# A change to a kernel

A Trainium2 kernel in Tile. Each change is traced through the code before it is run; then its result is given, and at the end why.

## The inputs

From the reference program:

~~~python
D_MODEL = 1024
BATCH = 1
SEQ = 512
DEPTH = 2
CHUNK = 64
Q_BLOCK = 128
N_A_LAYERS = DEPTH // 2
N_B_LAYERS = DEPTH - N_A_LAYERS
A_HEADS = 8
A_HEAD_DIM = D_MODEL // (2 * A_HEADS)
B_HEADS = 16
B_HEAD_DIM = D_MODEL // B_HEADS
LEFT_CHUNKS = 8
BAND_CHUNKS = LEFT_CHUNKS + 1
MAX_REL_DIST = 256
D_FF = -(-8 * D_MODEL // (3 * 256)) * 256
ROPE_THETA = 10000.0
LN_EPS = 1e-5
SUBLN_EPS = 1e-5
DEEPNORM_ALPHA = (2 * DEPTH) ** 0.25
DEEPNORM_BETA = (8 * DEPTH) ** -0.25
DEPTH_2 = 1
D_MIX = D_MODEL
D_A = D_MIX // 2
D_B = D_MIX - D_A
A_HEADS_2 = 4
A_BLOCK = 128
A_HEAD_DIM_2 = D_A // A_HEADS_2
B_HEADS_2 = 4
B_DK = D_B // 2
B_DV = D_B
B_HEAD_K = B_DK // B_HEADS_2
B_HEAD_V = B_DV // B_HEADS_2
B_GATE_RANK = 16
B_GATE_TAU = 16.0
D_FF_2 = 4 * D_MODEL
D_IN = 2 * D_A + 2 * B_DK + 2 * B_DV + B_GATE_RANK
EPS = 1e-6
_drawn_inputs = setup_inputs
def setup_inputs(seed=0):
    out = dict(first_inputs(seed))
    for name, value in second_inputs(seed + 1).items():
        if name != "x":
            out[name + "_2"] = value
    return out
def setup_inputs(seed=0):
    import zlib
    import numpy as np
    out = dict(_drawn_inputs(seed))
    spreads = {}
    factors = {'a_subln_g': 6.804,
     'b_rel_bias': 5.287,
     'gmlp_ln_g_2': 10.06,
     'gmlp_ln_b_2': 24.146,
     'gla_out_g_2': 2.927,
     'gmlp_bs_2': 3.905,
     'gmlp_out_g_2': 3.164}
    for name, (base, spread) in spreads.items():
        noise = np.random.default_rng([zlib.crc32(name.encode()), seed]).standard_normal(out[name].shape)
        drawn = base * np.exp(spread * noise) if base else spread * noise
        out[name] = __import__('jax').numpy.asarray(drawn.astype(out[name].dtype))
    for name, factor in factors.items():
        out[name] = (out[name] * factor).astype(out[name].dtype)
    return out
~~~

## The kernel

This version passes the check below.

~~~python
import math
from contextlib import ExitStack
import numpy as np
import concourse.bass as bass
import concourse.tile as tile
from concourse import mybir
from concourse._compat import with_exitstack
F32 = mybir.dt.float32
F32R = mybir.dt.float32r
AF = mybir.ActivationFunctionType
OP = mybir.AluOpType
AX = mybir.AxisListType
PE, SP = mybir.EngineType.PE, mybir.EngineType.SP
PSUM = bass.MemoryType.PSUM
S, D = 512, 1024
NT = S // 128
KT = D // 128
FF, FF2 = 2816, 4096
ALPHA = 4 ** 0.25
LAMBDA_INIT = 0.8 - 0.6 * math.exp(-0.3 * 0)
NEG = float(np.finfo(np.float32).min)
EPS_LN, EPS_2 = 1e-5, 1e-6
A_ORDER = (0, 8, 1, 2, 3, 9, 4, 5, 10, 6, 7, 11)
B_ORDER = A_ORDER
A_RATE, B_RATE = 3.7, 2.15
def _rope():
    inv = np.float32(10000.0) ** (-np.arange(0, 64, 2, dtype=np.float32) / np.float32(64))
    ang = inv[:, None].astype(np.float32) * np.arange(S, dtype=np.float32)[None, :]
    c, s = np.cos(ang).astype(np.float32), np.sin(ang).astype(np.float32)
    return np.concatenate([c, c, c, c]), np.concatenate([-s, s, -s, s])
class Weights:
    def __init__(self, nc, raw, pairs, specs, n_raw, n_pairs):
        self.nc, self.raw, self.pairs, self.specs = nc, raw, pairs, specs
        self.n_raw, self.n_pairs = n_raw, n_pairs
        self.loaded, self.split, self.released = 0, 0, 0
        self.r, self.p, self.extra = {}, {}, set()
    def load(self):
        i = self.loaded
        src, (a, b), n = self.specs[i]
        t = self.raw.tile([128, 1024], F32, name="wraw")
        v = t[:, :a * b].rearrange("p (a b) -> p a b", a=a)
        if n is not None:
            self.nc.gpsimd.memset(t[:, :a * b], 0.0)
            v = v[:, :, :n]
        self.nc.sync.dma_start(v, src)
        self.r[i] = t
        self.loaded += 1
    def _split(self, pool, steps=1):
        i = self.split
        while self.loaded <= i:
            self.load()
        _, (a, b), _ = self.specs[i]
        t = self.r.pop(i)
        hi = pool.tile([128, 1024], F32R, name="whi")
        lo = pool.tile([128, 1024], F32R, name="wlo")
        n = a * b // steps
        for s in range(steps):
            sl = slice(s * n, (s + 1) * n)
            self.nc.scalar.activation(hi[:, sl], t[:, sl], AF.Copy)
            self.nc.vector.tensor_tensor(lo[:, sl], t[:, sl], hi[:, sl].bitcast(F32), op=OP.subtract)
        self.p[i] = tuple(w[:, :a * b].rearrange("p (a b) -> p a b", a=a) for w in (hi, lo))
        self.split += 1
    def ahead(self, pool, n):
        for _ in range(n):
            self.extra.add(self.split)
            self._split(pool)
    def fill(self, steps=0):
        end = len(self.specs)
        if steps:
            return self._split(self.pairs, steps)
        while self.split < min(self.released + self.n_pairs + len(self.extra), end):
            self._split(self.pairs)
        while self.loaded < min(self.split + self.n_raw, end):
            self.load()
    def get(self, i):
        return self.p[i]
    def done(self, i):
        del self.p[i]
        assert i == self.released, (i, self.released)
        self.extra.discard(i)
        self.released += 1
        self.fill()
@with_exitstack
def body(ctx, tc, ins, out, stop=None, dbg=None):
    nc = tc.nc
    ts = lambda i: slice(i * 128, (i + 1) * 128)
    def bcast(src, n):
        return bass.AP(tensor=src.tensor, offset=src.offset, ap=[[0, 128], [1, n]])
    def cols(w, r0, nk, c0, n):
        ld = w.shape[-1]
        return bass.AP(tensor=w.tensor, offset=w.offset + r0 * ld + c0, ap=[[ld, 128], [128 * ld, nk], [1, n]])
    specs, at = [], {}
    def spec(key, w, r0, nk, c0, n, pad=None):
        at[key] = len(specs)
        specs.append((cols(w, r0, nk, c0, n), (nk, pad or n), n if pad else None))
    def rows(key, w, n):
        for k in range(n):
            spec((key, k), w, 128 * k, 1, 0, D)
    wqkv = ins["a_w_qkv"]
    for n in A_ORDER:
        if n < 8:
            spec(("aq", n), wqkv, 0, 8, 128 * n, 128)
            spec(("ak", n), wqkv, 0, 8, 1024 + 128 * n, 128)
        else:
            for s in range(2):
                spec(("av", n - 8, s), wqkv, 512 * s, 4, 2048 + 256 * (n - 8), 256)
    rows("awo", ins["a_w_o"], 8)
    def ffn_specs(l):
        w = ins["ffn_w_in"][l]
        for f in range(22):
            spec(("fg", l, f), w, 0, 8, 128 * f, 128)
            spec(("fu", l, f), w, 0, 8, FF + 128 * f, 128)
        rows(("fo", l), ins["ffn_w_out"][l], 22)
    ffn_specs(0)
    wkv, wq = ins["kv_w"], ins["b_w_q"]
    for n in B_ORDER:
        if n < 8:
            spec(("bq", n), wq, 0, 8, 128 * n, 128)
            spec(("bk", n), wkv, 0, 8, 128 * n, 128)
        else:
            for s in range(2):
                spec(("bv", n - 8, s), wkv, 512 * s, 4, 1024 + 256 * (n - 8), 256)
    rows("bwo", ins["b_w_o"], 8)
    ffn_specs(1)
    win = ins["w_in_2"]
    for n, c0 in (("zq", 1024), ("zk", 1280)):
        for f in range(2):
            spec((n, f), win, 0, 8, c0 + 128 * f, 128)
    spec("zlr", win, 0, 8, 2560, 16, 128)
    for n, c0 in (("zvb", 1536), ("zg", 2048), ("zv", 512), ("zu", 0)):
        for s in range(4):
            spec((n, s), win, 256 * s, 2, c0, 512)
    for k in (4, 5, 6, 7, 0, 1, 2, 3):
        spec(("wo2", k), ins["w_out_2"], 128 * k, 1, 0, D)
    for f in range(32):
        spec(("f1", f), ins["w_ff1_2"], 0, 8, 128 * f, 128)
    rows("f2", ins["w_ff2_2"], 32)
    const = ctx.enter_context(tc.tile_pool(name="const", bufs=1))
    raw = ctx.enter_context(tc.tile_pool(name="raw", bufs=3))
    pairs = ctx.enter_context(tc.tile_pool(name="pairs", bufs=5))
    small = ctx.enter_context(tc.tile_pool(name="small", bufs=4))
    psum = ctx.enter_context(tc.tile_pool(name="psum", bufs=8, space=PSUM))
    ctx.enter_context(tc.manual_schedule(engines={PE, SP}))
    x = [const.tile([128, D], F32, name=f"x{t}") for t in range(NT)]
    xh = const.tile([128, KT, S], F32R, name="xh")
    xl = const.tile([128, KT, S], F32R, name="xl")
    W = Weights(nc, raw, pairs, specs, 3, 5)
    def load_x(t):
        nc.sync.dma_start(x[t], ins["x"][0, ts(t), :])
    load_x(0)
    load_x(1)
    W.load()
    W.load()
    load_x(2)
    load_x(3)
    ident = const.tile([128, 128], F32, name="ident")
    nc.gpsimd.memset(ident, 1.0)
    nc.gpsimd.affine_select(ident, ident, pattern=[[-1, 128]], compare_op=OP.is_equal, fill=0.0, base=0,
                            channel_multiplier=1)
    ones = const.tile([128, 1], F32, name="ones")
    nc.vector.memset(ones, 1.0)
    mhalf = const.tile([128, 8], F32, name="mhalf")
    nc.vector.memset(mhalf, -0.5)
    gb = const.tile([128, 2, D], F32, name="gb")
    def rsqrt(r, v, scale, eps):
        n = v.shape[-1]
        u = small.tile([128, 8], F32, name="rs_in")
        nc.vector.tensor_scalar(u[:, :n], v, scale, eps, op0=OP.mult, op1=OP.add)
        nc.gpsimd.tensor_tensor(r, u[:, :n], mhalf[:, :n], op=OP.pow)
    def passes(ps, lhs, rhs, first, last, lsel, rsel):
        for n, (a, b) in enumerate(((0, 0), (0, 1), (1, 0))):
            nc.tensor.matmul(ps, lhs[a][lsel], rhs[b][rsel], start=first and n == 0, stop=last and n == 2)
    def bank(*shape):
        return psum.tile([128, *(shape or (512,))], F32, name="ps")
    def load_gb(g, b=None):
        nc.sync.dma_start(gb[:, 0], bcast(g, D))
        if b is not None:
            nc.sync.dma_start(gb[:, 1], bcast(b, D))
    def transposed(t, y=None):
        y = x[t] if y is None else y
        for c in range(2):
            p = bank(4, 128)
            for k in range(4):
                nc.tensor.transpose(p[:, k, :], y[:, ts(4 * c + k)], ident)
            hi, lo = (w[:, 4 * c:4 * c + 4, ts(t)] for w in (xh, xl))
            nc.scalar.activation(hi, p, AF.Copy)
            nc.vector.tensor_tensor(lo, p, hi.bitcast(F32), op=OP.subtract)
    def layer_norm(t, banks):
        st = small.tile([128, 8], F32, name="ln_st")
        for c in range(2):
            y = x[t][:, c * 512:(c + 1) * 512]
            nc.vector.scalar_tensor_tensor(y, y, ALPHA, banks[c], op0=OP.mult, op1=OP.add, accum_out=st[:, c:c + 1])
        nc.vector.tensor_scalar(st[:, 2:3], st[:, 0:1], st[:, 1:2], -1.0 / D, op0=OP.add, op1=OP.mult)
        for c in range(2):
            y = x[t][:, c * 512:(c + 1) * 512]
            nc.scalar.activation(banks[c], y, AF.Square, bias=st[:, 2:3], accum_out=st[:, 3 + c:4 + c])
        for c in range(2):
            sl = slice(c * 512, (c + 1) * 512)
            y = x[t][:, sl]
            nc.vector.scalar_tensor_tensor(y, y, st[:, 2:3], gb[:, 0, sl], op0=OP.add, op1=OP.mult)
        nc.vector.tensor_scalar(st[:, 5:6], st[:, 3:4], st[:, 4:5], 1.0 / D, op0=OP.add, op1=OP.mult)
        rsqrt(st[:, 6:7], st[:, 5:6], 1.0, EPS_LN)
        for c in range(2):
            sl = slice(c * 512, (c + 1) * 512)
            y = x[t][:, sl]
            nc.vector.scalar_tensor_tensor(y, y, st[:, 6:7], gb[:, 1, sl], op0=OP.mult, op1=OP.add)
    todo = {}
    def later(slot, f, *a):
        todo.setdefault(slot, []).append((f, a))
    def run_slots(stream=(), quota=None):
        stream, spent = list(stream), 0.0
        for slot in range(max(todo) + 1):
            units = []
            while stream and spent < quota(slot):
                cost, f = stream.pop(0)
                spent += cost
                units.append(f)
            parts = todo.get(slot, [])
            for n in range(max(len(parts), len(units))):
                if n < len(parts):
                    f, a = parts[n]
                    f(*a)
                if n < len(units):
                    units[n]()
        for _, f in stream:
            f()
        todo.clear()
    class Out:
        def __init__(self, key, order, operand):
            self.key, self.order, self.operand = key, list(order), operand
            self.banks, self.act = {}, {}
        def __call__(self, k, t):
            if t not in self.banks:
                self.banks[t] = [bank(), bank()]
            if k not in self.act:
                self.act[k] = self.operand(k)
            w = W.get(at[self.key, k])
            act = self.act[k]
            first, last = k == self.order[0], k == self.order[-1]
            for n, (a, b) in enumerate(((0, 0), (0, 1), (1, 0))):
                for c in range(2):
                    nc.tensor.matmul(self.banks[t][c], act[a][:, ts(t)], w[b][:, 0, c * 512:(c + 1) * 512],
                                     start=first and n == 0, stop=last and n == 2)
        def done(self, k):
            W.done(at[self.key, k])
    def out_phase(o, finish, after, tail, extra):
        head = o.order[:-tail]
        for n, k in enumerate(head):
            if extra and n == len(head) - W.n_pairs:
                W.ahead(*extra)
            for t in range(NT):
                o(k, t)
            o.done(k)
        for t in range(NT):
            for n, k in enumerate(o.order[-tail:]):
                o(k, t)
                if t == NT - 1:
                    o.done(k)
                if t >= 2 and n == tail // 2 - 1:
                    after(t - 2)
            finish(t, o.banks[t])
    def out_last(o, finish, after, early):
        for t in range(3):
            for n, k in enumerate(o.order[4:]):
                o(k, t)
                if t == 2 and n == 1:
                    after(0)
            finish(t, o.banks[t])
        ks = o.order if early == 3 else o.order[4:]
        for n, k in enumerate(ks):
            o(k, 3)
            o.done(k)
            if n == (2 if early == 3 else 1):
                after(1)
            if n == 6:
                after(2)
        finish(3, o.banks[3])
    def in_tiles(keys, evac, lead=0, tails=()):
        def run(key, p, a, b):
            w = W.get(at[key])
            for k in range(KT):
                passes(p[:, a:b], w, (xh, xl), k == 0, k == KT - 1, (slice(None), k), (slice(None), k, slice(a, b)))
        early = [bank() for _ in keys[:lead]]
        for n, key in enumerate(keys[:lead]):
            run(key, early[n], 0, 256)
            if n < len(tails):
                for f in tails[n]:
                    f()
        for n, key in enumerate(keys):
            p = early[n] if n < lead else bank()
            run(key, p, 256 if n < lead else 0, 512)
            W.done(at[key])
            evac(n, p)
    def part_project(key, state, part):
        if part == 0:
            state[key] = bank()
        p, w = state[key], W.get(at[key])
        for k in range(2 * part, 2 * part + 2):
            passes(p, w, (xh, xl), k == 0, k == KT - 1, (slice(None), k), (slice(None), k))
        if part == 3:
            W.done(at[key])
            return state.pop(key)
    def part_values(name, g, t, s, p):
        w = W.get(at[name, g, s])
        for k in range(4 * s, 4 * s + 4):
            passes(p, (xh, xl), w, k == 0, k == KT - 1, (slice(None), k, ts(t)), (slice(None), k % 4))
        if t == NT - 1:
            W.done(at[name, g, s])
    def projections(order, project, values):
        stream = []
        for n in order[1:]:
            if n < 8:
                stream += [(1.3, lambda n=n, w=w, c=c: project(n, w, c)) for w in range(2) for c in range(4)]
            else:
                stream += [(1.3, lambda g=n - 8, t=t, c=c: values(g, t, c)) for t in range(NT) for c in range(2)]
        return stream
    def attention_a(oT, wo):
        with ExitStack() as es:
            pool = lambda name, bufs, **kw: es.enter_context(tc.tile_pool(name=name, bufs=bufs, **kw))
            persist, work = pool("a_const", 1), pool("a_work", 2)
            cs = persist.tile([128, 2, S], F32, name="cs")
            lp = persist.tile([128, 4, 64], F32, name="lp")
            gcol = persist.tile([128, 1], F32, name="gcol")
            aT = tuple(persist.tile([128, 4, S], F32R, name=f"aT{q}") for q in "hl")
            lam = persist.tile([128, 4], F32, name="lam")
            def load_constants():
                nc.sync.dma_start(cs[:, 0], ins["rope_cos"])
                nc.sync.dma_start(cs[:, 1], ins["rope_sin"])
                nc.sync.dma_start(lp.rearrange("p a b -> p (a b)"), bcast(ins["a_lambda"], 256))
                nc.sync.dma_start(gcol, bass.AP(tensor=ins["a_subln_g"].tensor, offset=ins["a_subln_g"].offset,
                                                ap=[[1, 128], [1, 1]]))
            def constants():
                nc.vector.tensor_scalar(gcol, gcol, 1.0 - LAMBDA_INIT, None, op0=OP.mult)
                for m in range(2):
                    nc.vector.tensor_tensor(lp[:, 2 * m], lp[:, 2 * m], lp[:, 2 * m + 1], op=OP.mult)
                    nc.vector.tensor_reduce(lam[:, m:m + 1], lp[:, 2 * m], axis=AX.X, op=OP.add)
                nc.scalar.activation(lam[:, 0:2], lam[:, 0:2], AF.Exp)
                nc.vector.tensor_tensor(lam[:, 2:3], lam[:, 0:1], lam[:, 1:2], op=OP.subtract)
                nc.vector.tensor_scalar(lam[:, 3:4], lam[:, 2:3], LAMBDA_INIT, None, op0=OP.add)
                for a in aT:
                    nc.vector.memset(a[:, 3, 256:384].bitcast(F32), 0.0)
            qk, V, state = {}, {}, {}
            def rope(h, which, p):
                q, qs = x[3][:, :S], x[3][:, S:]
                r = work.tile([128, S], F32, name="r")
                nc.scalar.activation(q, p, AF.Copy)
                nc.vector.tensor_tensor(r, p, cs[:, 0], op=OP.mult)
                for g in range(4):
                    nc.scalar.dma_start(qs[32 * g:32 * g + 32], q[32 * (g ^ 1):32 * (g ^ 1) + 32])
                nc.gpsimd.tensor_tensor(qs, qs, cs[:, 1], op=OP.mult)
                nc.gpsimd.tensor_tensor(r, r, qs, op=OP.add)
                hi = work.tile([128, S], F32R, name=f"qkh{which}")
                lo = work.tile([128, S], F32R, name=f"qkl{which}")
                sc = 0.125 if which == 0 else 1.0
                nc.scalar.activation(hi, r, AF.Copy, scale=sc)
                nc.vector.scalar_tensor_tensor(lo, r, sc, hi.bitcast(F32), op0=OP.mult, op1=OP.subtract)
                qk[h, which] = (hi, lo)
            def project(h, which, part):
                p = part_project(("aq" if which == 0 else "ak", h), state, part)
                if p is not None:
                    rope(h, which, p)
            def values(g, t, c):
                if t == 0 and c == 0:
                    V[g] = tuple(work.tile([128, NT, 256], F32R, name=f"v{q}") for q in "hl")
                if t % 2 == 0 and c == 0:
                    state["v"] = bank(2, 256)
                p = state["v"]
                part_values("av", g, t, c, p[:, t % 2])
                if t % 2 == 1 and c == 1:
                    hi, lo = (v[:, t - 1:t + 1] for v in V[g])
                    nc.scalar.activation(hi, p, AF.Copy)
                    nc.vector.tensor_tensor(lo, p, hi.bitcast(F32), op=OP.subtract)
            soft = {}
            def scores(h, i):
                n = 128 * (i + 1)
                N = max(256, n)
                st = small.tile([128, 8], F32, name="a_st")
                e = x[(4 * h + i) % 3].rearrange("p (m k) -> p m k", m=2)
                ps = [bank(), bank()]
                for a, b in ((0, 0), (0, 1), (1, 0)):
                    for m in range(2):
                        sl = slice(64 * m, 64 * m + 64)
                        nc.tensor.matmul(ps[m][:, :N], qk[h, 0][a][sl, ts(i)], qk[h, 1][b][sl, :N],
                                         start=(a, b) == (0, 0), stop=a == 1)
                for m in range(2):
                    p = ps[m]
                    nc.vector.memset(p[0:64, n - 64:n], NEG)
                    nc.vector.tensor_reduce(st[:, m:m + 1], p[:, :n], axis=AX.X, op=OP.max, negate=True)
                    nc.scalar.activation(e[:, m, :n], p[:, :n], AF.Exp, bias=st[:, m:m + 1],
                                         accum_out=st[:, 2 + m:3 + m])
                nc.vector.reciprocal(st[:, 4:6], st[:, 2:4])
                nc.vector.tensor_tensor(st[:, 6:7], st[:, 5:6], lam[:, 3:4], op=OP.mult)
                nc.scalar.activation(e[:, 1, :n], e[:, 1, :n], AF.Copy, scale=st[:, 6:7])
                nc.vector.scalar_tensor_tensor(e[:, 0, :n], e[:, 0, :n], st[:, 4:5], e[:, 1, :n],
                                               op0=OP.mult, op1=OP.subtract)
                soft[h, i] = e
            def transposes(h, i):
                e = soft.pop((h, i))
                p = bank(4, 128)
                for j in range(i + 1):
                    nc.tensor.transpose(p[:, j], e[:, 0, ts(j)], ident)
                hi, lo = (a[:, 0:i + 1, ts(i)] for a in aT)
                nc.scalar.activation(hi, p[:, :i + 1], AF.Copy)
                nc.vector.tensor_tensor(lo, p[:, :i + 1], hi.bitcast(F32), op=OP.subtract)
            o_, ss = {}, {}
            def values_product(h):
                p = bank()
                for j in range(NT):
                    q0 = min(128 * j, 256)
                    passes(p[:, q0:], V[h // 2], aT, j == 0, j == NT - 1,
                           (slice(None), j, slice(128 * (h % 2), 128 * (h % 2) + 128)),
                           (slice(None), j, slice(q0, S)))
                o = work.tile([128, S], F32, name="a_o")
                sq = work.tile([128, S], F32, name="a_sq", bufs=1)
                nc.scalar.activation(o, p, AF.Copy)
                nc.scalar.activation(sq, o, AF.Square)
                o_[h] = (o, sq)
            def norm_sums(h):
                p = bank()
                for i in range(NT):
                    nc.tensor.matmul(p[:, i:i + 1], o_[h][1][:, ts(i)], ones, start=True, stop=True)
                r = small.tile([128, 4], F32, name="a_r")
                rsqrt(r, p[:, 0:4], 1.0 / 128, EPS_LN)
                ss[h] = r
            def norm_apply(h):
                p, o = bank(), o_[h][0]
                for i in range(NT):
                    nc.tensor.transpose(p[:, ts(i)], ss[h][:, i:i + 1].to_broadcast([128, 128]), ident)
                nc.vector.scalar_tensor_tensor(o, p, gcol, o, op0=OP.mult, op1=OP.mult)
                hi, lo = (w[:, h] for w in oT)
                nc.scalar.activation(hi, o, AF.Copy)
                nc.vector.tensor_tensor(lo, o, hi.bitcast(F32), op=OP.subtract)
            with tc.manual_schedule():
                transposed(0)
                transposed(1)
                W.fill(4)
                load_constants()
                W.fill()
            in_tiles([("aq", 0), ("ak", 0)], lambda n, p: rope(0, n, p), 2,
                     [[], [lambda: transposed(2), lambda: transposed(3), constants]])
            stream = projections(A_ORDER, project, values)
            stream += [(1.3, lambda k=k, t=t: wo(k, t)) for t in range(3) for k in range(4)]
            for _ in range(10):
                stream.pop(0)[1]()
            for h in range(8):
                for i in range(4):
                    later(4 * h + i, scores, h, i)
                    if i == 0 and h:
                        later(4 * h + 2, values_product, h - 1)
                    later(4 * h + i + 2, transposes, h, i)
                later(4 * h + 7, norm_sums, h)
                later(4 * h + 8, norm_apply, h)
            later(34, values_product, 7)
            run_slots(stream, lambda s: A_RATE * (s + 1) + 2.6)
    def splitter(pool, src):
        def operand(k):
            hi = pool.tile([128, S], F32R, name="sh")
            lo = pool.tile([128, S], F32R, name="sl")
            nc.scalar.activation(hi, src[:, k], AF.Copy)
            nc.vector.tensor_tensor(lo, src[:, k], hi.bitcast(F32), op=OP.subtract)
            return hi, lo
        return operand
    def ffn(l, tails, finish, after, extra):
        with tc.tile_pool(name="h", bufs=1) as hp, tc.tile_pool(name="hs", bufs=6) as hs, \
             tc.tile_pool(name="silu", bufs=2) as sp, tc.tile_pool(name="pairs_f", bufs=extra) as xp:
            h = hp.tile([128, 22, S], F32, name="h")
            gate = {}
            def evac(n, p):
                f = n // 2
                if n % 2 == 0:
                    gate[f] = sp.tile([128, S], F32, name="gate")
                    nc.scalar.activation(gate[f], p, AF.Silu)
                else:
                    nc.vector.tensor_tensor(h[:, f], p, gate.pop(f), op=OP.mult)
            keys = [k for f in range(22) for k in (("fg", l, f), ("fu", l, f))]
            in_tiles(keys, evac, 4, tails)
            load_gb(ins["ln_g"][l, 1], ins["ln_b"][l, 1])
            out_phase(Out(("fo", l), range(22), splitter(hs, h)), finish, after, 6, (xp, extra))
    def attention_b(oT, wo, tails):
        with ExitStack() as es:
            pool = lambda name, bufs, **kw: es.enter_context(tc.tile_pool(name=name, bufs=bufs, **kw))
            persist, work, dram = pool("b_const", 1), pool("b_work", 2), pool("b_dram", 1, space=bass.MemoryType.DRAM)
            ext = persist.tile([16, 640], F32, name="ext")
            tab = ins["b_rel_bias"]
            nc.gpsimd.dma_start(ext[:, 255:640], bass.AP(tensor=tab.tensor, offset=tab.offset, ap=[[513, 16], [1, 385]]))
            nc.vector.tensor_copy(ext[:, 0:255], ext[:, 255:256].to_broadcast([16, 255]))
            extd = dram.tile([16, 640], F32, name="extd")
            nc.gpsimd.dma_start(extd, ext)
            copies = dram.tile([16, 128, 640], F32, name="copies")
            aT = tuple(persist.tile([128, 4, S], F32R, name=f"aT{q}") for q in "hl")
            for a in aT:
                nc.vector.memset(a[:, 3, 256:384].bitcast(F32), 0.0)
            qk, V, bias, soft, state, o_ = {}, {}, {}, {}, {}, {}
            def load_bias(hd):
                t = work.tile([128, S], F32, name="bias", bufs=3)
                nc.gpsimd.dma_start(copies[hd], bass.AP(tensor=extd.tensor, offset=extd.offset + 640 * hd,
                                                        ap=[[0, 128], [1, 640]]))
                nc.gpsimd.dma_start(t, bass.AP(tensor=copies.tensor, offset=copies.offset + 128 * 640 * hd + 127,
                                               ap=[[639, 128], [1, S]]))
                nc.gpsimd.memset(t[0:64, 448:512], NEG)
                bias[hd] = t
            def split(j, which, p):
                hi = work.tile([128, S], F32R, name=f"qkh{which}")
                lo = work.tile([128, S], F32R, name=f"qkl{which}")
                sc = 0.125 if which == 0 else 1.0
                nc.scalar.activation(hi, p, AF.Copy, scale=sc)
                nc.vector.scalar_tensor_tensor(lo, p, sc, hi.bitcast(F32), op0=OP.mult, op1=OP.subtract)
                qk[j, which] = (hi, lo)
            def project(j, which, part):
                p = part_project(("bq" if which == 0 else "bk", j), state, part)
                if p is not None:
                    split(j, which, p)
            def values(g, t, c):
                if t == 0 and c == 0:
                    V[g] = work.tile([128, NT, 4, 2, 64], F32R, name="v")
                if t % 2 == 0 and c == 0:
                    state["v"] = bank(2, 256)
                p = state["v"]
                part_values("bv", g, t, c, p[:, t % 2])
                if t % 2 == 1 and c == 1:
                    for tt in range(2):
                        hi, lo = (V[g][:, t - 1 + tt, :, q] for q in range(2))
                        pv = p[:, tt].rearrange("p (h e) -> p h e", h=4)
                        nc.scalar.activation(hi, pv, AF.Copy)
                        nc.vector.tensor_tensor(lo, pv, hi.bitcast(F32), op=OP.subtract)
            def scores(hd, i):
                j, m = hd // 2, hd % 2
                n = 128 * (i + 1)
                N = max(256, n)
                st = small.tile([128, 4], F32, name="b_st")
                e = work.tile([128, S], F32, name="b_e", bufs=3)
                p = bank()
                sl = slice(64 * m, 64 * m + 64)
                passes(p[:, :N], qk[j, 0], qk[j, 1], True, True, (sl, ts(i)), (sl, slice(0, N)))
                nc.vector.tensor_tensor_reduce(e[:, :n], p[:, :n], bias[hd][:, S - n:], 1.0, NEG, OP.add, OP.max,
                                               st[:, 0:1])
                nc.vector.tensor_scalar(st[:, 1:2], st[:, 0:1], -1.0, None, op0=OP.mult)
                nc.scalar.activation(e[:, :n], e[:, :n], AF.Exp, bias=st[:, 1:2], accum_out=st[:, 2:3])
                nc.vector.reciprocal(st[:, 3:4], st[:, 2:3])
                nc.scalar.activation(e[:, :n], e[:, :n], AF.Copy, scale=st[:, 3:4])
                soft[hd, i] = e
            def transposes(hd, i):
                e = soft.pop((hd, i))
                p = bank(4, 128)
                for j in range(i + 1):
                    nc.tensor.transpose(p[:, j], e[:, ts(j)], ident)
                hi, lo = (a[:, 0:i + 1, ts(i)] for a in aT)
                nc.scalar.activation(hi, p[:, :i + 1], AF.Copy)
                nc.vector.tensor_tensor(lo, p[:, :i + 1], hi.bitcast(F32), op=OP.subtract)
            def values_product(hd):
                j, m = hd // 2, hd % 2
                p = bank()
                for kt in range(NT):
                    q0 = min(128 * kt, 256)
                    v = V[hd // 4][:, kt, hd % 4].rearrange("p q e -> p (q e)")
                    for q in range(2):
                        nc.tensor.matmul(p[:, q0:], v, aT[q][:, kt, q0:], start=kt == 0 and q == 0,
                                         stop=kt == NT - 1 and q == 1)
                if m == 0:
                    o_[j] = work.tile([128, S], F32, name="b_o", bufs=1)
                o, mine, other = o_[j], slice(64 * m, 64 * m + 64), slice(64 - 64 * m, 128 - 64 * m)
                nc.scalar.activation(o[mine], p[other], AF.Copy)
                nc.vector.tensor_tensor(o[mine], p[mine], o[mine], op=OP.add)
                if m == 1:
                    hi, lo = (w[:, j] for w in oT)
                    nc.scalar.activation(hi, o, AF.Copy)
                    nc.vector.tensor_tensor(lo, o, hi.bitcast(F32), op=OP.subtract)
            for hd in range(3):
                load_bias(hd)
            stream = projections(B_ORDER, project, values)
            stream += [(1.3, lambda k=k, t=t: wo(k, t)) for t in range(3) for k in range(4)]
            first = [stream.pop(0)[1] for _ in range(4)]
            in_tiles([("bq", 0), ("bk", 0)], lambda n, p: split(0, n, p), 2, [tails[0], [*first, *tails[-1]]])
            for _ in range(4):
                stream.pop(0)[1]()
            for hd in range(16):
                for i in range(4):
                    later(4 * hd + i, scores, hd, i)
                    if i == 0 and hd:
                        later(4 * hd + 2, values_product, hd - 1)
                    later(4 * hd + i + 2, transposes, hd, i)
                if hd + 3 < 16:
                    later(4 * hd + 4, load_bias, hd + 3)
            later(66, values_product, 15)
            run_slots(stream, lambda s: B_RATE * (s + 1) + 2.6)
    def rms(dst, src, g, eps):
        st = small.tile([128, 2], F32, name="rm_st")
        nc.scalar.activation(dst, src, AF.Square, accum_out=st[:, 0:1])
        rsqrt(st[:, 1:2], st[:, 0:1], 1.0 / D, eps)
        nc.vector.scalar_tensor_tensor(dst, src, st[:, 1:2], g, op0=OP.mult, op1=OP.mult)
    def add_rms(t, banks, g, m):
        st = small.tile([128, 4], F32, name="ar_st")
        for c in range(2):
            nc.scalar.activation(m[:, c * 512:(c + 1) * 512], banks[c], AF.Square, accum_out=st[:, c:c + 1])
        nc.vector.tensor_tensor(st[:, 2:3], st[:, 0:1], st[:, 1:2], op=OP.add)
        rsqrt(st[:, 3:4], st[:, 2:3], 1.0 / D, EPS_2)
        for c in range(2):
            sl = slice(c * 512, (c + 1) * 512)
            nc.vector.scalar_tensor_tensor(m[:, sl], banks[c], st[:, 3:4], g[:, sl], op0=OP.mult, op1=OP.mult)
            nc.vector.tensor_tensor(x[t][:, sl], x[t][:, sl], m[:, sl], op=OP.add)
    def mixers(mb, tails):
        wt = es2.enter_context(tc.tile_pool(name="m_const", bufs=1))
        load = lambda t, src, n: nc.gpsimd.dma_start(t, bcast(src, n))
        glng, glnb, goutg, boutg = (wt.tile([128, 512], F32, name=n) for n in ("glng", "glnb", "goutg", "boutg"))
        bs = wt.tile([128, 4], F32, name="bs")
        wT = tuple(wt.tile([128, 4, 128], F32R, name=f"wT{q}") for q in "hl")
        mask = wt.tile([128, 128], mybir.dt.uint32, name="mask")
        gw = wt.tile([16, 256], F32, name="gw")
        gbias = wt.tile([128, 2], F32, name="gbias")
        nc.gpsimd.dma_start(gw, ins["gla_gate_w_2"][0])
        nc.gpsimd.dma_start(gbias, bass.AP(tensor=ins["gla_gate_b_2"].tensor, offset=ins["gla_gate_b_2"].offset,
                                           ap=[[1, 128], [128, 2]]))
        chunks = lambda a: a.rearrange("p f (c k) -> p f c k", k=64)
        g_es = es2.enter_context(ExitStack())
        gp = g_es.enter_context(tc.tile_pool(name="gla", bufs=1))
        gw2 = g_es.enter_context(tc.tile_pool(name="gla_w", bufs=2))
        qe, ke, kd = (gp.tile([128, 2, S], F32, name=n) for n in ("qe", "ke", "kd"))
        dec = gp.tile([128, 2, 8], F32, name="dec")
        vb = gp.tile([128, NT, 512], F32, name="vb")
        kdT = gp.tile([128, NT, 256], F32, name="kdT")
        zlrT = gp.tile([16, S], F32, name="zlrT")
        def evac(n, p):
            if n < 2:
                nc.scalar.activation(qe[:, n], p, AF.Copy, scale=0.125)
            elif n < 4:
                nc.scalar.activation(ke[:, n - 2], p, AF.Copy)
            else:
                nc.scalar.activation(zlrT, p[0:16], AF.Copy)
        in_tiles([("zq", 0), ("zq", 1), ("zk", 0), ("zk", 1), "zlr"], evac, 4, tails)
        load(boutg, ins["gla_out_g_2"], 512)
        load(glng, ins["gmlp_ln_g_2"], 512)
        load(glnb, ins["gmlp_ln_b_2"], 512)
        load(goutg, ins["gmlp_out_g_2"], 512)
        nc.gpsimd.dma_start(bs, bass.AP(tensor=ins["gmlp_bs_2"].tensor, offset=ins["gmlp_bs_2"].offset,
                                        ap=[[1, 128], [128, 4]]))
        fm = gw2.tile([128, 128], F32, name="fm", bufs=1)
        nc.gpsimd.memset(fm, 1.0)
        nc.gpsimd.affine_select(fm, fm, pattern=[[1, 128]], compare_op=OP.is_ge, fill=0.0, base=0,
                                channel_multiplier=-1)
        nc.gpsimd.memset(fm[0:64, 64:128], 0.0)
        nc.vector.tensor_copy(mask, fm)
        gate_es = ExitStack()
        tp = gate_es.enter_context(tc.tile_pool(name="gate", bufs=1))
        def gates():
            reset = tp.tile([128, 512], F32, name="reset")
            nc.vector.memset(reset, 1.0)
            nc.vector.memset(reset.rearrange("p (c k) -> p c k", k=64)[:, :, 0:1], 0.0)
            A, B, C, E, F = (tp.tile([128, 2, S], F32, name=f"gt{n}") for n in "ABCEF")
            for f in range(2):
                p = bank()
                nc.tensor.matmul(p, gw[:, ts(f)], zlrT, start=True, stop=True)
                nc.vector.tensor_scalar(A[:, f], p, gbias[:, f:f + 1], 0.0, op0=OP.add, op1=OP.min)
                nc.vector.tensor_scalar(B[:, f], p, gbias[:, f:f + 1], 0.0, op0=OP.add, op1=OP.max)
            nc.vector.tensor_tensor(B, A, B, op=OP.subtract)
            nc.scalar.activation(B, B, AF.Exp)
            nc.scalar.activation(B, B, AF.Ln, bias=ones)
            nc.vector.tensor_tensor(A, A, B, op=OP.subtract)
            for f in range(2):
                nc.vector.tensor_tensor_scan(C[:, f], reset, A[:, f], 0.0, OP.mult, OP.add)
            last = chunks(C)[:, :, :, 63:64]
            nc.vector.tensor_tensor(chunks(A), chunks(C), last.to_broadcast([128, 2, 8, 64]), op=OP.subtract)
            nc.scalar.activation(B, C, AF.Exp, scale=0.0625)
            nc.scalar.activation(E, C, AF.Exp, scale=-0.0625)
            nc.scalar.activation(F, A, AF.Exp, scale=-0.0625)
            nc.scalar.activation(dec[:, :, :, None], last, AF.Exp, scale=0.0625)
            nc.vector.tensor_tensor(qe, qe, B, op=OP.mult)
            nc.vector.tensor_tensor(kd, ke, F, op=OP.mult)
            nc.vector.tensor_tensor(ke, ke, E, op=OP.mult)
        gates()
        gate_es.close()
        gp2 = g_es.enter_context(tc.tile_pool(name="gla2", bufs=1))
        sT = [gp2.tile([128, 2, 2, 128], F32, name=f"sT{t}") for t in range(NT)]
        states = gp2.tile([128, 8, 2, 128], F32, name="states")
        G = gp2.tile([128, NT, 512], F32, name="G")
        for t in range(NT):
            nc.vector.memset(sT[t], 0.0)
        def scores(t):
            for m in range(2):
                p = bank(2, 128)
                sl = slice(64 * m, 64 * m + 64)
                for f in range(2):
                    nc.tensor.matmul(p[:, f], ke[sl, f, ts(t)], qe[sl, f, ts(t)], start=True, stop=True)
                nc.vector.copy_predicated(sT[t][:, m], mask[:, None, :].to_broadcast([128, 2, 128]), p)
        def keys(t2):
            p = bank(2, 2, 128)
            for a in range(2):
                for f in range(2):
                    nc.tensor.transpose(p[:, a, f], kd[:, f, ts(2 * t2 + a)], ident)
            nc.scalar.activation(kdT[:, 2 * t2:2 * t2 + 2], p.rearrange("p a f k -> p a (f k)"), AF.Copy)
        def updates(t):
            for cc in range(2):
                c = 2 * t + cc
                if c == 7:
                    break
                p = bank(2, 128)
                sl = slice(64 * cc, 64 * cc + 64)
                for h in range(4):
                    nc.tensor.matmul(p[64 * (h % 2):64 * (h % 2) + 64, h // 2], kdT[sl, t, 64 * h:64 * h + 64],
                                     vb[sl, t, ts(h)], start=True, stop=True)
                if c == 0:
                    nc.scalar.activation(states[:, 1], p, AF.Copy)
                else:
                    for f in range(2):
                        nc.vector.scalar_tensor_tensor(states[:, c + 1, f], states[:, c, f], dec[:, f, c:c + 1],
                                                       p[:, f], op0=OP.mult, op1=OP.add)
        bt = {}
        def outputs(t):
            b = gw2.tile([128, 2, 2, 128], F32, name="bt")
            st = small.tile([128, 8], F32, name="g_st")
            for m in range(2):
                p = bank(2, 128)
                sl = slice(64 * m, 64 * m + 64)
                for f in range(2):
                    nc.tensor.matmul(p[:, f], sT[t][:, m, f], vb[:, t, ts(2 * f + m)], start=True, stop=False,
                                     skip_group_check=True)
                    for cc in range(2):
                        c = 2 * t + cc
                        if c:
                            nc.tensor.matmul(p[64 * cc:64 * cc + 64, f], qe[sl, f, 64 * c:64 * c + 64],
                                             states[sl, c, f], start=False, stop=cc == 1, skip_group_check=True)
                nc.scalar.activation(b[:, :, m], p, AF.Square)
                nc.vector.tensor_reduce(st[:, 2 * m:2 * m + 2], b[:, :, m], axis=AX.X, op=OP.add)
                rsqrt(st[:, 4 + 2 * m:6 + 2 * m], st[:, 2 * m:2 * m + 2], 1.0 / 128, EPS_2)
                for f in range(2):
                    nc.vector.scalar_tensor_tensor(b[:, f, m], p[:, f], st[:, 4 + 2 * m + f:5 + 2 * m + f],
                                                   G[:, t, ts(2 * f + m)], op0=OP.mult, op1=OP.mult)
            bt[t] = b
        def mix_transposed(t, src, dst, k0):
            p = bank(4, 128)
            for k in range(4):
                nc.tensor.transpose(p[:, k], src[:, ts(k)], ident)
            hi, lo = (w[:, k0:k0 + 4, ts(t)] for w in dst)
            nc.scalar.activation(hi, p, AF.Copy)
            nc.vector.tensor_tensor(lo, p, hi.bitcast(F32), op=OP.subtract)
        acc = {}
        def group(n, s, evac):
            if s == 0:
                acc[n] = [bank() for _ in range(NT)]
            w = W.get(at[n, s])
            for t in range(NT):
                for kk in range(2):
                    k = 2 * s + kk
                    passes(acc[n][t], (xh, xl), w, k == 0, k == KT - 1, (slice(None), k, ts(t)), (slice(None), kk))
                if s == 3:
                    evac(t, acc[n][t])
            W.done(at[n, s])
        def evac_vb(t, p):
            nc.scalar.activation(vb[:, t], p, AF.Copy)
        def evac_g(t, p):
            nc.scalar.activation(G[:, t], p, AF.Silu)
            nc.vector.tensor_tensor(G[:, t], G[:, t], boutg, op=OP.mult)
        M = {}
        def open_gmlp():
            g_es.close()
            mp = es2.enter_context(tc.tile_pool(name="gmlp", bufs=1))
            M["w"] = es2.enter_context(tc.tile_pool(name="gmlp_w", bufs=2))
            for n in ("u", "mx"):
                M[n] = mp.tile([128, NT, 512], F32, name="gm_" + n)
            M["v"] = tuple(mp.tile([128, NT, 512], F32R, name=f"gm_v{q}") for q in "hl")
        def spatial_weights():
            ws = M["w"].tile([128, 4, 128], F32, name="ws", bufs=1)
            nc.gpsimd.dma_start(ws, bass.AP(tensor=ins["gmlp_ws_2"].tensor, offset=ins["gmlp_ws_2"].offset,
                                            ap=[[128, 128], [128 * 128, 4], [1, 128]]))
            p = bank(4, 128)
            for h in range(4):
                nc.tensor.transpose(p[:, h], ws[:, h], ident)
            nc.vector.memset(p[64:128, :, 0:64], 0.0)
            nc.scalar.activation(wT[0], p, AF.Copy)
            nc.vector.tensor_tensor(wT[1], p, wT[0].bitcast(F32), op=OP.subtract)
        def evac_v(t, p):
            v = M["w"].tile([128, 512], F32, name="gv")
            st = small.tile([128, 6], F32, name="gv_st")
            mv = small.tile([128, 4], F32, name="gv_mv")
            nc.scalar.activation(v, p, AF.Gelu_apprx_tanh)
            nc.vector.bn_stats(st, v)
            nc.vector.bn_aggr(mv[:, 0:2], st)
            rsqrt(mv[:, 2:3], mv[:, 1:2], 1.0, EPS_2)
            nc.vector.scalar_tensor_tensor(v, v, mv[:, 0:1], glng, op0=OP.subtract, op1=OP.mult)
            nc.vector.scalar_tensor_tensor(v, v, mv[:, 2:3], glnb, op0=OP.mult, op1=OP.add)
            hi, lo = (w[:, t] for w in M["v"])
            nc.scalar.activation(hi, v, AF.Copy)
            nc.vector.tensor_tensor(lo, v, hi.bitcast(F32), op=OP.subtract)
        def spatial(h):
            p = bank(4, 128)
            passes(p, wT, M["v"], True, True, (slice(None), h), (slice(None), slice(None), ts(h)))
            nc.scalar.activation(M["mx"][:, :, ts(h)], p, AF.Identity, bias=bs[:, h:h + 1])
        gm = {}
        def evac_u(t, p):
            u, a = M["u"][:, t], M["mx"][:, t]
            nc.scalar.activation(u, p, AF.Gelu_apprx_tanh)
            nc.vector.tensor_tensor(a, u, a, op=OP.mult)
            st = small.tile([128, 2], F32, name="gu_st")
            nc.scalar.activation(u, a, AF.Square, accum_out=st[:, 0:1])
            rsqrt(st[:, 1:2], st[:, 0:1], 1.0 / 512, EPS_2)
            nc.vector.scalar_tensor_tensor(a, a, st[:, 1:2], goutg, op0=OP.mult, op1=OP.mult)
            gm[t] = a
        for g, (n, ev) in enumerate((("zvb", evac_vb), ("zg", evac_g), ("zv", evac_v), ("zu", evac_u))):
            for s in range(4):
                later(4 * g + s, group, n, s, ev)
        later(3, keys, 0)
        later(3, keys, 1)
        for t in range(NT):
            later(3 + t // 2, scores, t)
            later(4 + t // 2, updates, t)
        tr = lambda t: mix_transposed(t, bt[t].rearrange("p a b c -> p (a b c)"), mb, 0)
        for slot, f, t in ((8, outputs, 0), (8, outputs, 1), (9, tr, 0), (9, outputs, 2), (10, tr, 1), (10, outputs, 3),
                           (11, tr, 2), (11, tr, 3)):
            later(slot, f, t)
        todo[11] = [e for e in todo[11] if e[0] is not group] + [(open_gmlp, ())] + [e for e in todo[11] if e[0] is group]
        later(12, spatial_weights)
        for h in range(4):
            later(13 + h // 2, spatial, h)
        run_slots()
        def operand(k):
            return tuple(w[:, k - 4] for w in mb) if k >= 4 else (xh[:, k], xl[:, k])
        o = Out("wo2", (4, 5, 6, 7, 0, 1, 2, 3), operand)
        atr = lambda t: mix_transposed(t, gm[t], (xh, xl), 0)
        for k in o.order[:4]:
            o(k, 0)
        atr(0)
        atr(1)
        for k in o.order[:4]:
            o(k, 1)
        atr(2)
        atr(3)
        for t in (2, 3):
            for k in o.order[:4]:
                o(k, t)
                if t == 3:
                    o.done(k)
        return o
    def dump():
        for t in range(NT):
            nc.sync.dma_start(out[0, ts(t), :], x[t])
    def mixer_layer(l, attention, key, *a):
        with tc.tile_pool(name="oT", bufs=1) as op:
            oT = tuple(op.tile([128, 8, S], F32R, name=f"oT{q}") for q in "hl")
            o = Out(key, range(8), lambda k: tuple(w[:, k] for w in oT))
            attention(oT, o, *a)
            load_gb(ins["ln_g"][l, 0], ins["ln_b"][l, 0])
            if l == 0:
                for t in range(NT):
                    load_x(t)
            with tc.tile_pool(name="pairs_o", bufs=3) as xp:
                W.ahead(xp, 3)
                out_last(o, layer_norm, transposed, 3)
    T = transposed
    last = [[], [], [lambda: T(3)]]
    mixer_layer(0, attention_a, "awo")
    if stop == "a":
        return dump()
    ffn(0, last, layer_norm, T, 2)
    if stop == "f0":
        return dump()
    mixer_layer(1, attention_b, "bwo", [[lambda: T(2)], [lambda: T(3)]])
    if stop == "b":
        return dump()
    ys, y2 = {}, {}
    es2 = ctx.enter_context(ExitStack())
    yp = es2.enter_context(tc.tile_pool(name="y", bufs=2))
    g3 = es2.enter_context(tc.tile_pool(name="g3", bufs=1)).tile([128, D], F32, name="g3")
    def finish_f1(t, banks):
        layer_norm(t, banks)
        ys[t] = yp.tile([128, D], F32, name="y")
        rms(ys[t], x[t], g3, EPS_2)
    if stop == "f1":
        ffn(1, last, layer_norm, T, 1)
        return dump()
    nc.sync.dma_start(g3, bcast(ins["pre_mix_g_2"], D))
    after_f1 = lambda t: transposed(t, ys[t])
    ffn(1, last, finish_f1, after_f1, 1)
    mb = tuple(es2.enter_context(tc.tile_pool(name="mb" + q, bufs=1)).tile([128, 4, S], F32R, name="mb" + q)
               for q in "hl")
    wo2 = mixers(mb, [[lambda: after_f1(2)], [], [lambda: after_f1(3)]])
    es2.close()
    es3 = ctx.enter_context(ExitStack())
    yp2 = es3.enter_context(tc.tile_pool(name="y2", bufs=2))
    load_gb(ins["post_mix_g_2"], ins["pre_ff_g_2"])
    def finish_mix(t, banks):
        ys[t] = yp2.tile([128, D], F32, name="y")
        add_rms(t, banks, gb[:, 0], ys[t])
        rms(ys[t], x[t], gb[:, 1], EPS_2)
    after_mix = lambda t: transposed(t, ys[t])
    out_last(wo2, finish_mix, after_mix, 4)
    if stop == "mix":
        return dump()
    hp = es3.enter_context(tc.tile_pool(name="h2", bufs=1))
    hs = es3.enter_context(tc.tile_pool(name="hs2", bufs=5))
    h = hp.tile([128, 32, S], F32, name="h2")
    def evac_f1(n, p):
        nc.scalar.activation(h[:, n], p, AF.Relu)
        nc.vector.tensor_tensor(h[:, n], h[:, n], h[:, n], op=OP.mult)
    in_tiles([("f1", f) for f in range(32)], evac_f1, 4, [[lambda: after_mix(2)], [], [lambda: after_mix(3)]])
    nc.sync.dma_start(gb[:, 0], bcast(ins["post_ff_g_2"], D))
    def finish_ff(t, banks):
        add_rms(t, banks, gb[:, 0], yp2.tile([128, D], F32, name="y"))
        nc.scalar.dma_start(out[0, ts(t), :], x[t])
    out_phase(Out("f2", range(32), splitter(hs, h)), finish_ff, lambda t: None, 4, None)
_INS = ["x", "a_w_qkv", "a_lambda", "a_subln_g", "a_w_o", "kv_w", "b_w_q", "b_rel_bias", "b_w_o", "ln_g", "ln_b",
        "ffn_w_in", "ffn_w_out", "pre_mix_g_2", "w_in_2", "gmlp_ln_g_2", "gmlp_ln_b_2", "gmlp_ws_2", "gmlp_bs_2",
        "gmlp_out_g_2", "gla_gate_w_2", "gla_gate_b_2", "gla_out_g_2", "w_out_2", "post_mix_g_2", "pre_ff_g_2",
        "w_ff1_2", "w_ff2_2", "post_ff_g_2"]
def kernel(**inputs):
    import concourse.bacc as _bacc
    import concourse.tile as _tile
    from concourse.bass_utils import run_bass_kernel_spmd as _run
    nc = _bacc.Bacc("TRN2", target_bir_lowering=False, num_devices=1)
    arrays = {n: np.ascontiguousarray(inputs[n]) for n in _INS}
    arrays["rope_cos"], arrays["rope_sin"] = _rope()
    ins = {n: nc.dram_tensor("in_" + n, a.shape, mybir.dt.from_np(a.dtype), kind="ExternalInput").ap()
           for n, a in arrays.items()}
    out = nc.dram_tensor("out_0", (1, S, D), F32, kind="ExternalOutput").ap()
    with _tile.TileContext(nc) as tc:
        body(tc, ins, out)
    r = _run(nc, [{"in_" + n: a for n, a in arrays.items()}], core_ids=[0])
    return r.results[0]["out_0"]
~~~

## The check

Each version is built for the chip and then run in the instruction-level simulator with its race detector on. The run must end, and the outputs must be finite and agree with the reference within bounds. A version can fail by a data race, a semaphore race, a deadlock, NaN or inf, wrong values, a read of memory that it has not written, or a refusal by the build. The simulator fills memory that was never written with NaN and refuses most reads of bytes that still belong to an earlier tile. Tile gives a tile its slot at its first write; tiles of one tag take their slots in the order in which the code first writes them, while other ready work may be reordered; a deadlock over slots is found when the kernel is built. The race detector takes semaphore waits and drains, with what follows from them, as order. Queue order serves between TensorE's matmuls and transposes, except in the row-tile case below; on another engine it does not order a compute instruction's write after an earlier compute instruction's read, whatever the distance. It also counts as data races, when nothing orders them, two engines on one PSUM bank and 32-partition quadrant, reads included; two matmuls from different row tiles of one tiling mode into one bank and quadrant; and two Pool instructions in which different Q7 cores both read or both write the same 16 partitions, the cores being counted from each operand's start partition. A wait on an engine's compute instruction covers its earlier compute instructions. Most reads of SBUF or PSUM bytes last written under another tensor's name are refused, padding included.

## Change 1, to the kernel above

~~~diff
--- before.py
+++ after.py
@@ -22,7 +22,7 @@
 EPS_LN, EPS_2 = 1e-5, 1e-6
 A_ORDER = (0, 8, 1, 2, 3, 9, 4, 5, 10, 6, 7, 11)
 B_ORDER = A_ORDER
-A_RATE, B_RATE = 3.7, 2.15
+A_RATE, B_RATE = (3.4, 29, 2.0), (2.0, 54, 1.25)
 def _rope():
     inv = np.float32(10000.0) ** (-np.arange(0, 64, 2, dtype=np.float32) / np.float32(64))
     ang = inv[:, None].astype(np.float32) * np.arange(S, dtype=np.float32)[None, :]
@@ -207,11 +207,12 @@
     todo = {}
     def later(slot, f, *a):
         todo.setdefault(slot, []).append((f, a))
-    def run_slots(stream=(), quota=None):
-        stream, spent = list(stream), 0.0
+    def run_slots(stream=(), rate=(0, 0, 0)):
+        stream, spent, quota = list(stream), 0.0, 0.0
         for slot in range(max(todo) + 1):
+            quota += rate[0] if slot < rate[1] else rate[2]
             units = []
-            while stream and spent < quota(slot):
+            while stream and spent < quota:
                 cost, f = stream.pop(0)
                 spent += cost
                 units.append(f)
@@ -451,7 +452,7 @@
                 later(4 * h + 7, norm_sums, h)
                 later(4 * h + 8, norm_apply, h)
             later(34, values_product, 7)
-            run_slots(stream, lambda s: A_RATE * (s + 1) + 2.6)
+            run_slots(stream, A_RATE)
     def splitter(pool, src):
         def operand(k):
             hi = pool.tile([128, S], F32R, name="sh")
@@ -582,7 +583,7 @@
                 if hd + 3 < 16:
                     later(4 * hd + 4, load_bias, hd + 3)
             later(66, values_product, 15)
-            run_slots(stream, lambda s: B_RATE * (s + 1) + 2.6)
+            run_slots(stream, B_RATE)
     def rms(dst, src, g, eps):
         st = small.tile([128, 2], F32, name="rm_st")
         nc.scalar.activation(dst, src, AF.Square, accum_out=st[:, 0:1])
@@ -626,7 +627,7 @@
                 nc.scalar.activation(ke[:, n - 2], p, AF.Copy)
             else:
                 nc.scalar.activation(zlrT, p[0:16], AF.Copy)
-        in_tiles([("zq", 0), ("zq", 1), ("zk", 0), ("zk", 1), "zlr"], evac, 4, tails)
+        in_tiles([("zq", 0), ("zq", 1), ("zk", 0), ("zk", 1), "zlr"], evac, 5, tails)
         load(boutg, ins["gla_out_g_2"], 512)
         load(glng, ins["gmlp_ln_g_2"], 512)
         load(glnb, ins["gmlp_ln_b_2"], 512)
@@ -871,7 +872,7 @@
     ffn(1, last, finish_f1, after_f1, 1)
     mb = tuple(es2.enter_context(tc.tile_pool(name="mb" + q, bufs=1)).tile([128, 4, S], F32R, name="mb" + q)
                for q in "hl")
-    wo2 = mixers(mb, [[lambda: after_f1(2)], [], [lambda: after_f1(3)]])
+    wo2 = mixers(mb, [[], [lambda: after_f1(2)], [], [lambda: after_f1(3)]])
     es2.close()
     es3 = ctx.enter_context(ExitStack())
     yp2 = es3.enter_context(tc.tile_pool(name="y2", bufs=2))
@@ -890,7 +891,7 @@
     def evac_f1(n, p):
         nc.scalar.activation(h[:, n], p, AF.Relu)
         nc.vector.tensor_tensor(h[:, n], h[:, n], h[:, n], op=OP.mult)
-    in_tiles([("f1", f) for f in range(32)], evac_f1, 4, [[lambda: after_mix(2)], [], [lambda: after_mix(3)]])
+    in_tiles([("f1", f) for f in range(32)], evac_f1, 5, [[], [lambda: after_mix(2)], [], [], [lambda: after_mix(3)]])
     nc.sync.dma_start(gb[:, 0], bcast(ins["post_ff_g_2"], D))
     def finish_ff(t, banks):
         add_rms(t, banks, gb[:, 0], yp2.tile([128, D], F32, name="y"))
~~~

### Trace

**Step 1. The diff in order.**
- Hunk 1: `A_RATE`, `B_RATE` become triples (3.4, 29, 2.0) and (2.0, 54, 1.25).
- Hunk 2: `run_slots` takes `rate` and accumulates `quota` per slot. This moves projection and `wo` units among attention parts (tag `ps`, work tags `qkh*`, `qkl*`, `v`).
- Hunks 3 and 4: both attention calls pass the triple.
- Hunk 5: the mixers' `in_tiles` lead goes from 4 to 5 (five `early` banks, five weight pairs held).
- Hunk 6: the mixers' tails shift, so T(2) follows key 1 and T(3) follows key 3.
- Hunk 7: the `f1` lead is 5, with T(2) after key 1 and T(3) after key 4.

**Step 2. Does `run_slots` still run in every call?** The mixers call `run_slots()` with `rate=(0, 0, 0)`. The stream is empty, so `while stream and spent < quota` never enters. Leftovers are still flushed by `for _, f in stream`. The name `quota` is now a float, and no line calls it.

**Step 3. Attention A: do projections arrive before their readers?** `projections(A_ORDER…)` gives 88 units, and 12 `wo` units follow. Ten are popped first: eight for V[0] and two for head 1. The 90 left are numbered: head 1 in 1–6, head 2 in 7–14, head 3 in 15–22, V1 in 23–30, head 4 in 31–38, head 5 in 39–46, V2 in 47–54, head 6 in 55–62, head 7 in 63–70, V3 in 71–78, `wo` in 79–90. By the end of slot s, ceil(quota/1.3) units are out.

`later(4 * h + i, scores, h, i)` needs `qk[h, …]` at slot 4h:
- h=1: end of slot 3, quota 13.6, 11 units, 6 needed.
- h=2: 27.2, 21 units, 14 needed.
- h=3: 40.8, 32, 22 needed.
- h=4: 54.4, 42, 38 needed.
- h=5: 68.0, 53, 46 needed.
- h=6: 81.6, 63, 62 needed.
- h=7: 95.2, 74, 70 needed.

The margin at h=6 is one unit, yet enough.

**Step 4. Attention A: is V complete before `values_product`?** `values_product(h)` sits at slot 4h+6.
- V1, h=2, slot 14: end of slot 13 has quota 47.6, 37 units, 30 needed.
- V2, h=4, slot 22: 74.8, 58 units, 54 needed.
- V3, h=6, slot 30: slots 0–28 give 29 × 3.4 = 98.6, and slot 29 adds 2.0 for 100.6. After 77 units `spent` is 100.1 < 100.6, so unit 78 is taken.

V3 therefore ends in slot 29, exactly one slot ahead. The rounding gap of 0.5 is far above float error. A shortfall here would have read unwritten V rows; there is none.

**Step 5. Attention A: can slower units hold slots into a cycle?** The new quota 3.4(s+1) or less is below the old 3.7(s+1)+2.6 at each slot, so no unit runs earlier. Writers of two-slot tags such as `qkh0` therefore meet their released predecessors no earlier in the emitted order than before. For instance, V3's first evacuation comes at unit 74, in slot 27, and V1's last reader `values_product(3)` is at slot 18.

For PSUM, `wo` opens two banks per t. Unit 79 falls in slot 30 (102.6), t=1 starts with unit 83 by slot 33 (108.6 gives 84), and t=2 with unit 87 in slot 35. All projection banks are closed by unit 78. With six `wo` banks held, two remain. The PE items left there are `norm_sums(7)` and `norm_apply(7)`, each needing one bank. While `scores(7, 3)` runs in slot 31, only t=0 is open. No item needs a bank that a later PE instruction must free.

`wo` reads `oT[:, k]` for k ≤ 3; `norm_apply(3)` is at slot 20. Its weights, `awo` 0–3, are all split by V3's first `W.done` call, since `fill` keeps five pairs ahead.

**Step 6. Attention B.** Four units go in the tails and four after, which completes V0. Of the 92 left: j=1 in 1–8, j=2 to 16, j=3 to 24, V1 to 32, j=4 to 40, j=5 to 48, V2 to 56, j=6 to 64, j=7 to 72, V3 to 80, `wo` 81–92. `qk[j]` is first read at slot 8j:
- j=1: quota 16, 13 units ≥ 8.
- j=2: 32, 25 ≥ 16.
- j=3: 48, 37 ≥ 24.
- j=4: 64, 50 ≥ 40.
- j=5: 80, 62 ≥ 48.
- j=6: 96, 74 ≥ 64.
- j=7: 108 + 2.5 = 110.5, at least 85 ≥ 72.

V[g] is read from slot 16g+6:
- V1 at 22: quota 44, 34 ≥ 32.
- V2 at 38: 76, 59 ≥ 56.
- V3 at 54: 108, 84 ≥ 80.

`wo` starts around slot 52 and reads `oT` rows through k=3, whose `values_product(7)` is at slot 34. t=2's banks open with unit 89 at slot 59 (115.5 > 114.4). Two banks then remain for `scores` (one), `transposes` (one) and `values_product` (one), the first released by VectorE and the other two by ScalarE and VectorE, without later PE work. The new quota is again under 2.15(s+1)+2.6 throughout.

**Step 7. Lead 5 in the mixers: do five weight pairs exist at once?** `fill` splits while `self.split < released + n_pairs + len(extra)`, with `n_pairs` = 5. The `extra` index added by `W.ahead` at n = 11 of `ffn(1)` is fo 16, discarded inside that ffn. On entry `released` is `at["zq", 0]`, and `zlr` is released + 4, so `W.get` finds it. The pool has `bufs=5`. The slot for `zlr` is that of fo 21, freed by matmuls already earlier on PE. The next split waits for key 0's second half, and nothing in the five first halves needs it.

**Step 8. PSUM and data in the mixers.** PE order is key 0, key 1, T(2), key 2, key 3, T(3), key 4, then the second halves. First halves read `xh`, `xl` columns 0:256, written by T(0) and T(1) in `out_phase`. Columns 256:512 are written by both tails before the second loop. When T(3) takes two banks, four early banks are live; with key 4 the total is seven. T(2)'s banks and the ffn output banks are freed by evacuation and layer norm, which wait on no later PE work. The second half's `start` clears bits, not data, in its bank (the Trainium skill's page "PSUM — Partial Sum Buffer"), so the finished 0:256 columns survive. `zlr` columns 16–127 come from a memset raw tile, and its evacuation reads `p[0:16]`.

**Step 9. Lead 5 in `f1`.** `out_last` with `early` = 4 releases `wo2` keys in order, leaving f1 0–4 split. The order is keys 0, 1, T(2), 2, 3, 4, T(3). Five early banks plus T(3)'s two make seven. `banks[3]` is read out by `finish_mix(3)`, which T(3) needs anyway. While `banks[3]` and T(2)'s pair linger, key 4 may stall, but those readers depend only on earlier work. `ys` has two slots: `ys[2]` follows T(0), `ys[3]` follows T(1), both already emitted. T(3) precedes key 0's second half. Keys 5 onward take banks that the readers of earlier tiles free.

**Step 10. Weighing.** No hunk adds an instruction kind or a new operand. The riskiest access is `values_product(6)` reading V3 at slot 30, closed by slot 29's quota of 100.6 admitting unit 78. Next is head 6 with a margin of one unit. The forecast is that the version passes, the leftover doubt being PSUM slot pressure around lead 5.

Verdict before the run: it passes the check (chance of passing: 92 in 100).

### Result

The version passed the check.

## Why change 1 passed

A near version read memory that it had not written, or went out of bounds:

~~~text
RuntimeError: Attempt to read data for sbuf tensor v_6690 (id: 701) accessed memory that's potentially conflicting with
  - v_5351 (line 516, id: 547)
~~~

From that version to this one:

~~~diff
--- before.py
+++ after.py
@@ -23,5 +23,5 @@
 A_ORDER = (0, 8, 1, 2, 3, 9, 4, 5, 10, 6, 7, 11)
 B_ORDER = A_ORDER
-A_RATE, B_RATE = (3.4, 29, 2.0), (1.85, 55, 1.2)
+A_RATE, B_RATE = (3.4, 29, 2.0), (2.0, 54, 1.25)
 def _rope():
     inv = np.float32(10000.0) ** (-np.arange(0, 64, 2, dtype=np.float32) / np.float32(64))
~~~

The place that broke is attention B's `values_product`: the code gives it no check that the units filling `V[hd // 4]` have been emitted. For V1, V2 and V3 only the rate, set against the fixed unit order and slots, guarantees that.

After the eight V0 units, V2 is units 49–56. `values_product(8)` sits in slot 38, first among that slot's parts, so it runs before that slot's units.

The near version's `(1.85, 55, 1.2)` gives 38 × 1.85 = 70.3 by the end of slot 37, which admits 55 units of cost 1.3. Unit 56, which evacuates V2's rows 2 and 3, came after the read. `work` has `bufs=2`, so V2 takes V0's slot. The message refuses a read of `v_6690` over `v_5351`; these are likely V2 and V0, as it does not name groups. V3 was short too: 99.9 by the end of slot 53 gives 77 units, where `values_product(12)` needs 80.

The passing `(2.0, 54, 1.25)` gives 76 and 59 units before slot 38, and 108 and 84 units before slot 54. V1 has 34 against 32. The rule that a read of bytes still held by an earlier tile is refused comes from the check and the message; the counts come from the code.

On a chip. No chip run of this version is shown, and a pass in the simulator leaves that open.

The trace in hindsight. The forecast was right. Step 6 decided it: its V1, V2 and V3 counts of 34, 59 and 84 against 32, 56 and 80 recount correctly, and they cover the place where the near version broke. Step 4's 78 units by the end of slot 29 in attention A also recounts. Step 10 ranked attention A's `values_product(6)` and head 6 as riskiest; the near run shows attention B's value groups are exposed to the rate too. The pass settles, for the build and simulator, the doubt about PSUM slots with five early banks. No step rested on left-out lines.

To carry over. When a change slows the rate at which a fixed schedule interleaves producers with consumers, count the units emitted before each consumer's slot, for every value group as well as every projection, and include the order inside the slot.
